# A change to a kernel

A Trainium2 kernel in raw Bass. Each change is traced through the code before it is run; then its result is given, and at the end why.

## The inputs

From the reference program:

~~~python
D_MODEL = 1024
BATCH = 1
SEQ = 512
DEPTH = 1
HG_HEADS = 4
HG_KDIM = 128
HG_VDIM = 128
HG_WIDTH = HG_HEADS * HG_KDIM
HG_CHUNK = 64
ATT_GROUPS = ((128, 1), (512, 4), (2048, 16))
ATT_HEADS_PER_GROUP = 4
ATT_HEAD_DIM = 128
N_ATT_HEADS = ATT_HEADS_PER_GROUP * len(ATT_GROUPS)
ATT_QKV_WIDTH = N_ATT_HEADS * ATT_HEAD_DIM
ATT_WIDTH = ATT_HEADS_PER_GROUP * ATT_HEAD_DIM
ATT_BLOCK = 128
ALIBI_MAX = 8.0
COL_WIDTHS = (HG_WIDTH, HG_WIDTH, HG_HEADS * HG_VDIM, HG_HEADS * HG_VDIM,
              ATT_QKV_WIDTH, ATT_QKV_WIDTH, ATT_QKV_WIDTH, D_MODEL, D_MODEL)
IN_COLS = sum(COL_WIDTHS)
D_FF = 2816
CONV_W = 3
N_MOD = 6
EPS = 1e-6
kernel_name = "hybrid_hgrn2_dilated_attn_convffn_adaln"
_drawn_inputs = setup_inputs
def setup_inputs(seed: int = 0) -> dict:
    key = jax.random.key(seed)
    ks = jax.random.split(key, 18)
    nrm = jax.random.normal
    f32 = jnp.float32
    D = D_MODEL
    return {
        "x": nrm(ks[0], (BATCH, SEQ, D), f32),
        "c": nrm(ks[1], (BATCH, D), f32),
        "w_ada": nrm(ks[2], (DEPTH, D, N_MOD * D), f32) * (0.5 * D ** -0.5),
        "b_ada": nrm(ks[3], (DEPTH, N_MOD * D), f32) * 0.01,
        "g_norm_mix": 1.0 + 0.02 * nrm(ks[4], (DEPTH, D), f32),
        "w_in": nrm(ks[5], (DEPTH, D, IN_COLS), f32) * D ** -0.5,
        "lb_logits": 0.1 * nrm(ks[6], (DEPTH + 1, HG_WIDTH), f32),
        "g_hg_norm": 1.0 + 0.02 * nrm(ks[7], (DEPTH, HG_HEADS, HG_VDIM), f32),
        "w_branch_a": nrm(ks[8], (DEPTH, HG_HEADS * HG_VDIM, D), f32) * (HG_HEADS * HG_VDIM) ** -0.5,
        "w_branch_b": nrm(ks[9], (DEPTH, ATT_WIDTH, D), f32) * ATT_WIDTH ** -0.5,
        "w_out": nrm(ks[10], (DEPTH, D, D), f32) * D ** -0.5,
        "g_norm_ffn": 1.0 + 0.02 * nrm(ks[11], (DEPTH, D), f32),
        "w_up": nrm(ks[12], (DEPTH, D, 2 * D_FF), f32) * D ** -0.5,
        "conv_w": nrm(ks[13], (DEPTH, CONV_W, D_FF), f32) * CONV_W ** -0.5,
        "conv_b": 0.01 * nrm(ks[14], (DEPTH, D_FF), f32),
        "w_down": nrm(ks[15], (DEPTH, D_FF, D), f32) * D_FF ** -0.5,
        "g_final": 1.0 + 0.02 * nrm(ks[16], (D,), f32),
    }
def setup_inputs(seed=0):
    import zlib
    import numpy as np
    out = dict(_drawn_inputs(seed))
    spreads = {}
    factors = {'b_ada': 3.143,
     'g_norm_mix': 4.412,
     'lb_logits': 8.0,
     'g_hg_norm': 7.074,
     'g_norm_ffn': 13.767,
     'conv_b': 39.059,
     'g_final': 8.287}
    for name, (base, spread) in spreads.items():
        noise = np.random.default_rng([zlib.crc32(name.encode()), seed]).standard_normal(out[name].shape)
        drawn = base * np.exp(spread * noise) if base else spread * noise
        out[name] = __import__('jax').numpy.asarray(drawn.astype(out[name].dtype))
    for name, factor in factors.items():
        out[name] = (out[name] * factor).astype(out[name].dtype)
    return out
~~~

## The kernel

This version passes the check below. Parts that the changes do not touch are left out, as marked.

~~~python
from contextlib import ExitStack
import numpy as np
import concourse.bass as bass
from concourse import mybir
F32 = mybir.dt.float32
F32R = mybir.dt.float32r
I8 = mybir.dt.int8
ALU = mybir.AluOpType
ACT = mybir.ActivationFunctionType
AX_X = mybir.AxisListType.X
P = 128
D = 1024
S = 512
KT = D // P
TT = S // P
HEADS = 4
# ... lines 17 to 19 left out
HW = HEADS * 128
GROUPS = ((128, 1), (512, 4), (2048, 16))
NG = len(GROUPS)
# ... lines 23 to 29 left out
PAIRS = 2 * NG
U_HQ, U_HF, U_HI = 0, 2, 4
U_PAIR = 6
U_HG = U_PAIR + 3 * PAIRS
U_GA = U_HG + 2
U_GB = U_GA + 4
U_A = U_GB + 4
U_B = U_A + 2
# ... lines 38 to 41 left out
C_HG, C_AQ = 3 * HW, 4 * HW
C_AK, C_AV = C_AQ + NG * HW, C_AQ + 2 * NG * HW
C_GATES = C_AQ + 3 * NG * HW
LEVELS = 7
SLOT_DIAG = 4
SLOT_LEVEL = 6
SLOT_HVT = 6
# ... lines 49 to 55 stand in the diff
MOD_UNITS = {}
# ... lines 57 to 62 stand in the diff
def score_banks(p):
    return 2 if p // 2 == 0 else 1
def plan_banks():
    uses, table, turn = [0] * 8, {}, {"gemm": 0, "small": 0, "rows": 0, "start": 0, "mod1": 0, "fourth": 0, "turn": 0, "out": 0}
    def use(name, pool):
        banks = {"gemm": (0, 1, 2), "small": (3, 4, 5, 6, 7), "rows": (2,), "start": (3, 4),
# ... lines 69 to 82 left out
    for u in range(U_UP):
# ... lines 84 to 89 left out
        for name in small_products(u):
            use(name, "small")
# ... lines 92 to 101 left out
def tiles_of(u):
# ... lines 103 to 105 left out
    if U_A <= u < U_OUT:
        return 4
    return 2 if u < U_OUT else 0
def small_products(u):
# ... lines 110 to 120 left out
    if u == SLOT_SS:
        names += [("ss", h) for h in range(HEADS)]
    for p in range(PAIRS):
# ... lines 124 to 127 left out
            if pair(p)[2] > 1:
                names += [("V", p, i) for i in range(2)]
            names += [("T", p, hh, j) for hh in range(2) for j in range(score_banks(p))]
# ... lines 131 to 143 stand in the diff
BANKS = plan_banks()
BLOCKS0 = [(0, 0), (1, 0), (1, 1), (2, 1), (2, 2), (3, 2), (3, 3)]
# ... lines 146 to 152 left out
def layer_kernel(nc, x, c, w_ada, b_ada, g_norm_mix, w_in, lb_logits, g_hg_norm, w_branch_a, w_branch_b, w_out,
                 g_norm_ffn, w_up, conv_w, conv_b, w_down, g_final, out):
    with ExitStack() as ctx:
        BASE = 16512
        def at(name, kb, shape, dt=F32):
            return nc.alloc_sbuf_tensor_at(name, shape, dt, offset=BASE + int(kb * KB))
# ... lines 159 to 161 left out
        raw.append(at("w_raw_2", 48, [P, 2048]))
        whi.append(at("w_hi_2", 64, [P, 2048], F32R))
        wlo.append(at("w_lo_2", 72, [P, 2048], F32R))
        h_hi = at("h_hi", 168, [P, KT, S], F32R)
        h_lo = at("h_lo", 184, [P, KT, S], F32R)
        x_in = at("x_in", 0, [P, TT, D])
        xn_in = at("xn_in", 16, [P, TT, D])
# ... lines 169 to 174 left out
        hv = at("hv", 24, [P, TT, HW])
        hv_features = at("hv_features", 104, [P, HEADS, S])
        hk_turned = at("hk_turned", 96, [P, HEADS, 2, P])
# ... lines 178 to 188 stand in the diff
        ya_lo = at("ya_lo", 48, [P, HEADS, S], F32R)
        qa = at("qa", 64, [P, 2, S])
# ... lines 191 to 194 left out
        probT = at("probT", 83, [P, 2, 7 * P])
        og = at("og", 90, [P, NG, HEADS, S])
# ... lines 197 to 202 stand in the diff
        sga = at("sga", 0, [P, KT, S])
        sgb = at("sgb", 16, [P, KT, S])
        m_hi = at("m_hi", 90, [P, KT, S], F32R)
        m_lo = at("m_lo", 32, [P, KT, S], F32R)
        x1 = at("x1", 48, [P, TT, D])
        g1_row = at("g1_row", 72, [P, D])
        g2_row = at("g2_row", 112, [P, D])
        gf_row = at("gf_row", 108, [P, D])
        xn_ffn = at("xn_ffn", 0, [P, TT, D])
# ... lines 212 to 216 left out
        xg = at("xg", 168, [P, TT, D])
        squares = at("squares", 184, [P, TT, D])
# ... lines 219 to 224 left out
        def small(name, cols, rows=P, dt=F32):
            nonlocal off
            t = at(name, off, [rows, cols], dt)
            off += -(-cols * 4 // 32) * 32 / KB
# ... lines 229 to 234 stand in the diff
        dint = at("dint", 119, [P, P], mybir.dt.int32)
        c_rows = small("c_rows", P, KT)
        vec_rows = small("vec_rows", P, N_VEC)
        conv_rows = small("conv_rows", P, 88)
        vec = small("vec", N_VEC)
        convc = small("convc", 88)
        mod = small("mod", 48)
        csig = small("csig", 8)
        csilu = small("csilu", 8)
        lbd = small("lbd", 4)
        lb = small("lb", 4)
        oml = small("oml", 4)
# ... lines 247 to 252 stand in the diff
        rstd = small("rstd", 12)
        nmax = small("nmax", 48)
        ssum = small("ssum", 48)
        mx = small("mx", 8)
        eglast = small("eglast", HEADS * NCHUNK)
        epsc = small("epsc", 1)
        mhalf = small("mhalf", 4)
# ... lines 260 to 262 left out
        def sem(name):
            return ctx.enter_context(nc.semaphore(name))
# ... lines 265 to 301 left out
        ssq_done = sem("ssq_done")
        sig_done = sem("sig_done")
# ... lines 304 to 309 stand in the diff
        wg_out, wg_in = sem("wg_out"), [sem("wg_in_even"), sem("wg_in_odd")]
        mdiff_done, wexp_done, crow_done = sem("mdiff_done"), sem("wexp_done"), sem("crow_done")
# ... lines 312 to 317 stand in the diff
        mean_last = sem("mean_last")
        y_last = {(t, half): sem(f"y_tile{t}_half{half}") for t, half in OUT_HALVES}
        x2_done, y_done, out_done = sem("x2_done"), sem("y_done"), sem("out_done")
        def claim(eng, name):
            b, n = BANKS[name]
            if n:
                eng.wait_ge(free[b], n)
            return bank[b]
        def filled(ins, name):
            ins.then_inc(full[BANKS[name][0]], 1)
        def ready(eng, name):
            b, n = BANKS[name]
            eng.wait_ge(full[b], n + 1)
            return bank[b]
        def release(ins, name):
            ins.then_inc(free[BANKS[name][0]], 1)
        def evacuated(eng, name):
            b, n = BANKS[name]
            eng.wait_ge(free[b], n + 1)
# ... lines 337 to 354 left out
        def unit_source(u):
# ... lines 356 to 362 left out
            if u < U_A:
                return cols_of(w_in, C_GATES + 256 * (u - U_GA))
            if u < U_OUT:
                w, j = (w_branch_a, u - U_A) if u < U_B else (w_branch_b, u - U_B)
# ... lines 367 to 373 left out
        def _(sp):
            def rows(dst, r0, src, n):
                sp.dma_start(dst[r0:r0 + n, :], src).then_inc(vec_in, 16)
            def load_unit(u, src, slot):
                sp.wait_ge(hi_done, u - 1)
# ... lines 379 to 384 stand in the diff
            for t in range(TT):
                sp.dma_start(x_in[:, t, :], x_tok[:, t, :]).then_inc(x_in_s[t], 16)
            def ada_half(j, half):
                ks = slice(4 * half, 4 * half + 4)
                for i in range(2):
                    sp.dma_start(ada[j][:, ks, 256 * i:256 * i + 256],
                                 cols_of(w_ada, D * i + 256 * j)[:, ks, :]).then_inc(ada_in[j][half], 16)
            def first_shares(j):
                for u in range(2):
                    sp.dma_start(raw[u][:, 512 * j:512 * j + 512].rearrange("p (k c) -> p k c", c=256),
# ... lines 395 to 412 left out
            ready(sp, ("mod1", 1))
            sp.dma_start(raw[2][:, :].rearrange("p (k c) -> p k c", c=256), unit_source(2)).then_inc(raw_in[0], 16)
# ... lines 415 to 424 stand in the diff
                    sp.dma_start(wg_dram, m_row[:, :, :]).then_inc(wg_out, 16)
                    sp.wait_ge(wg_out, 16)
                    group_rows(0)
                    ready(sp, ("mod2", max(MOD_UNITS)))
                    group_rows(1)
                if SLOT_BC + 3 < u <= SLOT_BC + 5:
                    h = u - SLOT_BC - 2
                    sp.wait_ge(ybfull_done, h - 1)
                    group_rows(h)
                if u - 1 == MOD_SLOT:
                    ready(sp, ("o", HEADS - 1))
                for n in MOD_UNITS.get(u - 1, ()):
                    if n >= MOD_FIRST + 2:
                        sp.wait_ge(part_done, n - MOD_FIRST - 1)
                    sp.dma_start(ada2[n % 2][:, :, :], cols_of(w_ada, 256 * n)).then_inc(ada2_in[n % 2], 16)
            with sp.Fori(0, FT // 2) as i:
# ... lines 441 to 444 left out
            with sp.Fori(0, FT // 4) as i:
# ... lines 446 to 448 left out
            sp.wait_ge(y_done, 1)
            sp.dma_start(out_tok[:, 0, :], x1[:, 0, :]).then_inc(out_done, 16)
            for t, half in OUT_HALVES:
                cols = slice(512 * half, 512 * half + 512)
                sp.wait_ge(y_last[t, half], 1)
                sp.dma_start(out_tok[:, t, cols], x1[:, t, cols]).then_inc(out_done, 16)
            sp.wait_ge(out_done, 16 * (1 + len(OUT_HALVES)))
        @block.gpsimd
        def _(pool):
# ... lines 458 to 495 left out
            def low_h(k):
                pool.wait_ge(h_hi_done, k + 1)
                pool.tensor_tensor(h_lo[:, k, :], h_part(k), h_hi[:, k, :].bitcast(F32),
                                   ALU.subtract).then_inc(h_lo_done[k], 1)
            def low_h2(half, k):
                pool.wait_ge(h2_hi_done, half * KT + k + 1)
                pool.tensor_tensor(h_lo[:, k, HALF[half]], h2_part(half, k), h_hi[:, k, HALF[half]].bitcast(F32),
                                   ALU.subtract).then_inc(h2_lo_done[half][1], 1)
# ... lines 504 to 516 left out
            def low_share(j, u):
# ... lines 518 to 522 left out
                pool.tensor_tensor(wlo[u][:, cols], raw[u][:, cols], whi[u][:, cols].bitcast(F32),
                                   ALU.subtract).then_inc(lo_share if j < KT // 2 - 1 else lo_done, 1)
# ... lines 525 to 556 left out
            def final_weight(t, cols):
                pool.wait_ge(x2_done, 2 * t + (2 if cols.stop == D else 1))
# ... lines 559 to 574 left out
        def _(act):
            def high_part(slot, landed):
                act.wait_ge(raw_in[slot], landed - 16)
                act.activation(whi[slot][:, :], raw[slot][:, :], ACT.Copy).then_inc(hi_done, 1)
# ... lines 579 to 594 left out
            def first_h(j):
                act.wait_ge(mod1_done, j + 1)
                for k in (2 * j, 2 * j + 1):
# ... lines 598 to 600 left out
                    release(act.activation(h_part(k), b[:, :], ACT.Identity, scale=a1[:, k:k + 1],
                                           bias=mod[:, k:k + 1]), ("xT", 0, k))
                    evacuated(act, ("xT", 0, k))
                    act.activation(h_hi[:, k, :], h_part(k), ACT.Copy).then_inc(h_hi_done, 1)
            def high_share(j, u):
                cols = slice(512 * j, 512 * j + 512)
                act.activation(whi[u][:, cols], raw[u][:, cols],
                               ACT.Copy).then_inc(hi_share if j < KT // 2 - 1 else hi_done, 1)
            act.wait_ge(consts, 1)
            evacuated(act, "cT")
# ... lines 611 to 614 left out
            for t in range(TT - 1):
                act.activation(xn_in[:, t, :], x_in[:, t, :], ACT.Copy, scale=rstd[:, t:t + 1]).then_inc(xn_done[0], 1)
# ... lines 617 to 624 left out
            def small_results(u):
                if u in (SLOT_HVT + 1, SLOT_HVT + 2):
                    for t in range(2 * (u - SLOT_HVT) - 2, 2 * (u - SLOT_HVT)):
                        b = ready(act, ("hvT", t))
                        release(act.activation(hv[:, t, :], b[:, :], ACT.Copy), ("hvT", t))
                if u == SLOT_DIAG:
                    act.wait_ge(f_done, HEADS)
                    act.activation(hp[:, :, :], hp[:, :, :], ACT.Ln).then_inc(logf_done, 1)
                if SLOT_LEVEL <= u < SLOT_LEVEL + LEVELS:
                    level_exp(u - SLOT_LEVEL)
# ... lines 635 to 643 stand in the diff
                        src, dst = (a.rearrange("p (pr two tok) -> p pr two tok", two=2, tok=P)
# ... lines 645 to 650 stand in the diff
                        release(act.activation(o_rs[:, h, :], b[:, :], ACT.Ln, scale=1.0 / 128, bias=epsc[:, :]), ("ss", h))
                    for h in range(HEADS):
                        evacuated(act, ("ss", h))
                        act.activation(o_rs[:, h, :], o_rs[:, h, :], ACT.Exp, scale=-0.5).then_inc(rs_done, 1)
                for p in range(PAIRS):
# ... lines 656 to 658 left out
                    if u == s + 2:
                        if p:
                            ready(act, ("O", p - 1, 1))
# ... lines 662 to 664 left out
                if u == SLOT_KDT:
# ... lines 666 to 676 left out
                    act.activation(m_row[:, :, :], m_row[:, :, :], ACT.Exp).then_inc(wexp_done, 1)
                if SLOT_BC < u <= SLOT_BC + HEADS:
# ... lines 679 to 692 stand in the diff
                dv = dec[:, :, :].rearrange("p h (blk pos tok) -> p (h blk) pos tok", pos=2, tok=half)
                act.wait_ge(d1_done, j + 1)
# ... lines 695 to 708 left out
            def copy_probT(p, hh):
                for j in range(score_banks(p)):
                    b = ready(act, ("T", p, hh, j))
                    n = sum(block_bank(p, i)[0] == j for i in range(len(blocks_of(p)))) * P
                    release(act.activation(probT[:, hh, 3 * P * j:3 * P * j + n], b[:, 0:n], ACT.Copy), ("T", p, hh, j))
            def scatter_o(p, hh):
                g, h0, d = pair(p)
                b = ready(act, ("O", p, hh))
                release(act.activation(og[:, g, h0 + hh, :].rearrange("p (l res) -> p res l", res=d),
                                    b[:, :].rearrange("p (res l) -> p res l", res=d), ACT.Copy), ("O", p, hh))
            def gather_row(dst, name, g):
                d = ORDER[g]
                b = ready(act, (name, g))
                release(act.activation(dst[:, g, :].rearrange("p (l res) -> p res l", res=d),
                                    b[0:HEADS, :].rearrange("p (res l) -> p res l", res=d), ACT.Copy), (name, g))
            def evacuate(u):
# ... lines 725 to 745 left out
                elif U_HG <= u < U_GA:
# ... lines 747 to 752 left out
                    for t in range(2):
                        h = 2 * (u - U_HG) + t
                        act.wait_ge(yfull_done, h + 1)
                        act.activation(ya_hi[:, h, :], yh[:, h, :], ACT.Copy).then_inc(yahi_done, 1)
# ... lines 757 to 763 left out
                elif U_B <= u < U_OUT:
                    if u == U_B:
                        act.wait_ge(yblo_done, HEADS)
                    for t in range(4):
                        f = 4 * (u - U_B) + t
                        act.wait_ge(mfull_done, f + 1)
                        act.activation(m_hi[:, f, :], sgb[:, f, :], ACT.Copy).then_inc(mhi_done, 1)
# ... lines 771 to 794 left out
            def high_pair(half, j):
                k = 2 * j
                act.wait_ge(h2_tmp_done, half * KT // 2 + j + 1)
                act.activation(h_hi[:, k, HALF[half]], h2_part(half, k), ACT.Copy).then_inc(h2_hi_done, 1)
# ... lines 799 to 805 left out
                act.activation(h_hi[:, k, HALF[half]], h2_part(half, k), ACT.Copy).then_inc(h2_hi_done, 1)
# ... lines 807 to 815 left out
            with act.Fori(0, FT // 2) as i:
# ... lines 817 to 827 left out
                for t in range(2):
                    bk, n = BANKS[f"val{t}"]
                    act.wait_ge(free[bk], i + (n + 1))
                    act.activation(act_hi[:, bass.ds(2 * i + t, 1), :].rearrange("p a s -> p (a s)"), gelu[:, t, :],
                                   ACT.Copy).then_inc(ahi_done, 1)
# ... lines 833 to 860 left out
        def _(pe):
            def mm(o, lhsT, rhs, start=True, stop=True, **kw):
                return pe.matmul(o, lhsT, rhs, start=start, stop=stop, **kw)
            def transpose(o, i):
                return pe.transpose(o, i, ident[0:i.shape[0], 0:i.shape[0]])
# ... lines 866 to 921 left out
            def first_two_tiles(u, width):
# ... lines 923 to 930 left out
                if u == U_B:
                    pe.wait_ge(yblo_done, HEADS)
# ... lines 933 to 998 left out
            def small(u):
# ... lines 1000 to 1007 left out
                if u == SLOT_DIAG:
# ... lines 1009 to 1011 left out
                    for h in range(HEADS):
                        b = claim(pe, ("diag", h))
                        for t in range(TT):
# ... lines 1015 to 1017 left out
                            else:
                                ins = mm(b[:, tok], hk[:, h, tok], hq[:, h, tok])
                        filled(ins, ("diag", h))
                if SLOT_LEVEL <= u < SLOT_LEVEL + LEVELS:
# ... lines 1022 to 1024 left out
                    for i in range(2):
                        b = claim(pe, ("lev", j, i))
                        for n in range(4):
                            h, t = 2 * i + n // 2, 2 * (n % 2)
                            ins = mm(b[:, n * P:(n + 1) * P], z[:, h, t * P:(t + 1) * P], z[:, h, (t + 1) * P:(t + 2) * P])
                        filled(ins, ("lev", j, i))
                if u == SLOT_UPD:
                    for t in range(TT):
                        evacuated(pe, ("hvT", t))
                    for c in range(NCHUNK - 1):
                        evacuated(pe, ("kdT", c))
                        b = claim(pe, ("upd", c))
                        for h in range(HEADS):
                            ins = mm(b[:, h * P:(h + 1) * P], kd[:, c, h * P:(h + 1) * P], hv[:, c, h * P:(h + 1) * P])
                        filled(ins, ("upd", c))
                if u == SLOT_O:
                    for c in range(NCHUNK - 1):
                        evacuated(pe, ("upd", c))
                    for i in range(2):
                        evacuated(pe, ("lev", LEVELS - 1, i))
                    for h in range(HEADS):
                        b = claim(pe, ("o", h))
                        for t in range(TT):
                            tok = slice(t * P, (t + 1) * P)
                            mm(b[:, tok], hv[:, t, h * P:(h + 1) * P], scT[:, h, tok], start=t == 0, stop=False,
                               skip_group_check=True)
                        for c in range(1, NCHUNK):
                            tok = slice(c * P, (c + 1) * P)
                            ins = mm(b[:, tok], st[:, c - 1, h * P:(h + 1) * P], zz[0][:, h, tok], start=False,
                                     stop=c == NCHUNK - 1, skip_group_check=True)
# ... lines 1055 to 1063 stand in the diff
                        for t in range(2):
                            evacuated(pe, ("g", s - 2, t))
                            evacuated(pe, ("g", s - 1, t))
                        scores(p)
                    if u == s + 1 and pair(p)[2] > 1:
                        for t in range(2):
                            evacuated(pe, ("g", s, t))
                        for i in range(2):
                            b = claim(pe, ("V", p, i))
# ... lines 1073 to 1075 left out
                            filled(ins, ("V", p, i))
                    if u == s + 1:
                        for hh in range(2):
                            pe.wait_ge(prob_done, 2 * p + hh + 1)
                            bb = [claim(pe, ("T", p, hh, j)) for j in range(score_banks(p))]
                            n_blocks = len(blocks_of(p))
                            for n in range(n_blocks):
                                j, col = block_bank(p, n)
                                ins = transpose(bb[j][:, col:col + P], prob[:, hh, n * P:(n + 1) * P])
                                if n == n_blocks - 1 or block_bank(p, n + 1)[0] != j:
                                    filled(ins, ("T", p, hh, j))
                    if u == s + 2:
                        if pair(p)[2] > 1:
                            for i in range(2):
                                evacuated(pe, ("V", p, i))
                        else:
                            for t in range(4):
                                evacuated(pe, ("g", s, t))
                        for hh in range(2):
                            b = claim(pe, ("O", p, hh))
                            for j in range(score_banks(p)):
                                evacuated(pe, ("T", p, hh, j))
                            blocks = blocks_of(p)
                            for n, (q, k) in enumerate(blocks):
                                first = n == 0 or blocks[n - 1][0] != q
                                last = n == len(blocks) - 1 or blocks[n + 1][0] != q
                                ins = mm(b[:, q * P:(q + 1) * P], va[:, k, hh * P:(hh + 1) * P],
                                         probT[:, hh, n * P:(n + 1) * P], first, last)
# ... lines 1104 to 1110 stand in the diff
                        filled(ins, ("kdT", t))
                if u in (SLOT_STAT, SLOT_STAT + 1):
                    name, src = (("mT", nmax), ("sT", ssum))[u - SLOT_STAT]
                    for g in range(NG):
                        b = claim(pe, (name, g))
                        for q in range(TT):
# ... lines 1117 to 1131 stand in the diff
                        ins = modulation(b, 2 * i, n, part2[n % 4])
                    filled(ins, ("mod2", u - 1))
            def growing_products(j, u):
# ... lines 1135 to 1139 left out
                if j == 0:
                    for t in range(2):
                        claim(pe, ("g", u, t))
                def both_tiles(k, w, a, stop):
                    for t in range(2):
                        o = bank[BANKS["g", u, t][0]]
                        ins = mm(o[:, :], w[:, k, t * P:(t + 1) * P], a[:, k, :], k == 0 and w is parts[0] and a is h_hi, stop,
                                 skip_group_check=True)
                        if stop:
                            filled(ins, ("g", u, t))
# ... lines 1150 to 1232 left out
        def _(dve):
# ... lines 1234 to 1286 left out
            def low_h(k):
                dve.wait_ge(h_hi_done, k + 1)
                tt(h_lo[:, k, :], h_part(k), h_hi[:, k, :].bitcast(F32), ALU.subtract).then_inc(h_lo_done[k], 1)
            def low_h2(half, k):
                dve.wait_ge(h2_hi_done, half * KT + k + 1)
                tt(h_lo[:, k, HALF[half]], h2_part(half, k), h_hi[:, k, HALF[half]].bitcast(F32),
                   ALU.subtract).then_inc(h2_lo_done[half][0], 1)
# ... lines 1294 to 1297 left out
            for j in range(KT // 2):
                pair_sums(j)
                if j == 0:
# ... lines 1301 to 1303 left out
                    tt(lbd[:, :], vec[:, LB:LB + 4], vec[:, LB + 4:LB + 8], ALU.subtract).then_inc(lbd_done, 1)
# ... lines 1305 to 1318 left out
            def small_results(u):
# ... lines 1320 to 1326 left out
                if u - 2 in MOD_UNITS:
                    units = MOD_UNITS[u - 2]
# ... lines 1329 to 1332 left out
                    release(dve.tensor_reduce(mod[:, cols], turned_sums, AX_X, ALU.add), ("mod2", u - 2))
                    evacuated(dve, ("mod2", u - 2))
                    tt(mod[:, cols], mod[:, cols], vec[:, cols], ALU.add).then_inc(mod2_done, 1)
                if u == max(MOD_UNITS) + 2:
                    dve.wait_ge(mod2_done, len(MOD_UNITS))
                    stt(a2[:, :], mod[:, 32:40], 1.0, vec[:, G_FFN:G_FFN + 8], ALU.add, ALU.mult)
                    link(ts(gp[:, 0:8], mod[:, 16:24], 1.0, None, ALU.add))
                    ts(gp[:, 8:16], mod[:, 40:48], 1.0, None, ALU.add).then_inc(gp_done, 1)
                if u == SLOT_DIAG + 1:
                    for h in range(HEADS):
                        b = ready(dve, ("diag", h))
                        release(dve.copy_predicated(scT[:, h, :], diag[:, :], b[:, :]), ("diag", h))
# ... lines 1345 to 1348 left out
                if u == SLOT_KDT:
# ... lines 1350 to 1352 left out
                    tt(dc, pc[:, :, CHUNK - 1:CHUNK].broadcast_to([P, HEADS * NCHUNK, CHUNK]), pc, ALU.subtract).then_inc(kdif_done, 1)
                if u == SLOT_KDT + 1:
                    dve.wait_ge(kdec_done, 1)
                    for t in range(TT - 1):
                        b = ready(dve, ("kdT", t))
# ... lines 1358 to 1367 stand in the diff
                        softmax_max(p, 0)
                    if u == s + 2:
                        if p:
                            ready(dve, ("O", p - 1, 1))
                        if pair(p)[2] > 1:
                            for i in range(2):
                                b = ready(dve, ("V", p, i))
                                release(dve.tensor_copy(va[:, 2 * i:2 * i + 2, :],
                                                     b[:, :].rearrange("p (res e) -> p res e", res=2)), ("V", p, i))
                        for j in range(score_banks(p)):
                            b = ready(dve, ("T", p, 0, j))
                            n = sum(block_bank(p, i)[0] == j for i in range(len(blocks_of(p)))) * P
                            release(dve.tensor_copy(probT[:, 0, 3 * P * j:3 * P * j + n], b[:, 0:n]), ("T", p, 0, j))
                    if u == s + 3:
                        g, h0, d = pair(p)
                        b = ready(dve, ("O", p, 0))
                        release(dve.tensor_copy(og[:, g, h0, :].rearrange("p (l res) -> p res l", res=d),
                                             b[:, :].rearrange("p (res l) -> p res l", res=d)), ("O", p, 0))
                if SLOT_LEVEL <= u < SLOT_LEVEL + LEVELS:
                    level_products(u - SLOT_LEVEL)
                if u == SLOT_KDT:
# ... lines 1389 to 1392 left out
                for p in range(PAIRS):
# ... lines 1394 to 1401 left out
            def level_scores(j):
                half = 1 << j
                dve.wait_ge(masks_done, j + 1)
                for i in range(2):
                    b = ready(dve, ("lev", j, i))
                    src = b[:, :].rearrange("p (n blk pos tok) -> p n blk pos tok", n=4, pos=2, tok=half)
# ... lines 1408 to 1420 left out
            def level_sums(j):
# ... lines 1422 to 1426 left out
                tt(v["d"][:, :, 0, :], total, v["p"][:, :, 0, :], ALU.subtract).then_inc(d1_done, 1)
# ... lines 1428 to 1505 left out
            def merge_groups(h):
# ... lines 1507 to 1513 left out
                tt(yb_lo[:, h, :], og[:, 0, h, :], yb_hi[:, h, :].bitcast(F32), ALU.subtract).then_inc(yblo_done, 1)
# ... lines 1515 to 1521 left out
            def evacuate(u):
# ... lines 1523 to 1536 left out
                elif u < U_PAIR:
                    for t in range(2):
                        h = 2 * (u - U_HI) + t
                        b = ready(dve, ("g", u, t))
                        src, dst = (a.rearrange("p (pr two tok) -> p pr two tok", two=2, tok=P)
# ... lines 1542 to 1559 left out
                elif u < U_GA:
                    for t in range(2):
# ... lines 1562 to 1564 left out
                        release(tt(sgt[:, h % 2, :], b[:, :], sgt[:, h % 2, :], ALU.mult), ("g", u, t))
                        evacuated(dve, ("g", u, t))
                        tt(yh[:, h, :], yh[:, h, :], sgt[:, h % 2, :], ALU.mult).then_inc(yfull_done, 1)
                    for t in range(2):
                        h = 2 * (u - U_HG) + t
                        dve.wait_ge(yahi_done, h + 1)
                        tt(ya_lo[:, h, :], yh[:, h, :], ya_hi[:, h, :].bitcast(F32), ALU.subtract).then_inc(yalo_done, 1)
                elif U_A <= u < U_B:
                    for t in range(4):
                        f = 4 * (u - U_A) + t
                        if t == 0 and u == U_A:
                            for v in range(U_GA, U_A):
                                for i in range(2):
                                    evacuated(dve, ("g", v, i))
                        b = ready(dve, ("g", u, t))
                        release(tt(sga[:, f, :], sga[:, f, :], b[:, :], ALU.mult), ("g", u, t))
                elif U_B <= u < U_OUT:
                    for t in range(4):
                        f = 4 * (u - U_B) + t
                        b = ready(dve, ("g", u, t))
                        release(tt(sgb[:, f, :], sgb[:, f, :], b[:, :], ALU.mult), ("g", u, t))
                        evacuated(dve, ("g", u, t))
                        tt(sgb[:, f, :], sgb[:, f, :], sga[:, f, :], ALU.add).then_inc(mfull_done, 1)
                        if f:
                            merged_low(f - 1)
                    if u == U_OUT - 1:
                        merged_low(KT - 1)
# ... lines 1592 to 1599 stand in the diff
                        for t in range(TT):
                            residual(0, t)
            def residual(c, t):
                gated(c, t)
                added(c, t)
            def gated(c, t):
                b = ready(dve, ("out", c, t))
                link(tt(b[:, :], b[:, :], g1_row[:, 512 * c:512 * c + 512], ALU.mult))
            def added(c, t):
                b, cols = bank[BANKS["out", c, t][0]], slice(512 * c, 512 * c + 512)
                release(tt(x1[:, t, cols], x1[:, t, cols], b[:, :], ALU.add), ("out", c, t))
            def merged_low(f):
                dve.wait_ge(mhi_done, f + 1)
                tt(m_lo[:, f, :], sgb[:, f, :], m_hi[:, f, :].bitcast(F32), ALU.subtract).then_inc(mlo_done, 1)
            def mean_square(t):
                dve.wait_ge(ssp_done, TT + t + 1)
                stt(ssq[:, TT + t:TT + t + 1], ssp[:, 4 * t + 1:4 * t + 2], 1.0 / D, mean0[:, t:t + 1], ALU.mult,
# ... lines 1617 to 1620 left out
            def last_tiles():
                dve.wait_ge(ssp_done, TT)
                link(ts(mean0[:, :], ssp[:, :].rearrange("p (t v) -> p t v", v=4)[:, :, 0], 1.0 / D, EPS, ALU.mult, ALU.add))
# ... lines 1624 to 1627 left out
                xn_again(1, slice(0, D))
# ... lines 1629 to 1646 left out
            for u in range(U_UP):
                small_results(u)
                for n in MOD_UNITS.get(u, ()):
                    dve.wait_ge(ada2_in[n % 2], 16 * ((n - MOD_FIRST) // 2 + 1))
                    if n >= MOD_FIRST + 4:
                        ready(dve, ("mod2", max(v for v in MOD_UNITS if MOD_UNITS[v][0] <= n - 4)))
                    partial_sums(ada2[n % 2], part2[n % 4][:, :])
                evacuate(u)
                if u == SLOT_KDT:
# ... lines 1656 to 1664 left out
            with dve.Fori(0, FT // 2) as i:
# ... lines 1666 to 1680 left out
                for t in range(2):
                    dve.wait_ge(ahi_done, 2 * i + t + 1)
                    hi = act_hi[:, bass.ds(2 * i + t, 1), :].rearrange("p a s -> p (a s)")
# ... lines 1684 to 1691 stand in the diff
            def first_mean(t):
                col = 2 * TT + t
                dve.wait_ge(sq_done, TT + 2 * t + 1)
                link(ts(ssq[:, col:col + 1], ssp[:, 2 * t:2 * t + 1], 1.0 / D, EPS, ALU.mult, ALU.add))
            def full_mean(t):
                col = 2 * TT + t
                dve.wait_ge(sq_done, TT + 2 * t + 2)
                stt(ssq[:, col:col + 1], ssp[:, 2 * t + 1:2 * t + 2], 1.0 / D, ssq[:, col:col + 1], ALU.mult,
# ... lines 1700 to 1705 left out
            for t in range(TT):
                for half in range(2):
                    cols = slice(512 * half, 512 * half + 512)
                    b = ready(dve, ("y", t, half))
                    link(tt(b[:, :], b[:, :], g2_row[:, cols], ALU.mult))
# ... lines 1711 to 1722 left out
def kernel(**inputs):
# ... lines 1724 to 1727 left out
    for name in _INS:
        a = np.ascontiguousarray(inputs[name])
        arrays[f"in_{name}_dram"] = a
        args.append(nc.dram_tensor(f"in_{name}_dram", a.shape, mybir.dt.from_np(a.dtype), kind="ExternalInput").ap())
    shape, dtype = _OUT
    args.append(nc.dram_tensor("out_dram", shape, mybir.dt.from_np(np.dtype(dtype)), kind="ExternalOutput").ap())
# ... lines 1734 to 1736 left out
~~~

## The check

Each version is built for the chip and then run in the instruction-level simulator with its race detector on. The run must end, and the outputs must be finite and agree with the reference within bounds. A version can fail by a data race, a semaphore race, a deadlock, NaN or inf, wrong values, a read of memory that it has not written, or a refusal by the build. The simulator fills memory that was never written with NaN and refuses most reads of bytes that still belong to an earlier tile.

## Change 1, to the kernel above

~~~diff
--- before.py
+++ after.py
@@ -49,7 +49,6 @@
 SLOT_KDT, SLOT_UPD, SLOT_O, SLOT_SS = 13, 14, 15, 16
 SLOT_STAT = U_PAIR + 3 * PAIRS + 2
 SLOT_BC = SLOT_STAT + 3
-SLOT_ROW = U_A
 MOD_FIRST = 8
 OUT_HALVES = ((1, 0), (2, 1), (1, 1), (2, 0), (3, 0), (3, 1))
 MOD_SLOT, MOD_TWICE = 17, (19, 20, 22, 23, 26)
@@ -57,6 +56,7 @@
 for _u in range(MOD_SLOT, MOD_SLOT + 11):
     _n = MOD_FIRST + sum(len(v) for v in MOD_UNITS.values())
     MOD_UNITS[_u] = tuple(range(_n, _n + (2 if _u in MOD_TWICE else 1)))
+SLOT_GATES = max(MOD_UNITS) + 3
 def pair(p):
     g = p // 2
     return g, 2 * (p % 2), ORDER[g]
@@ -131,13 +131,13 @@
         if u == s + 2:
             names += [("O", p, hh) for hh in range(2)]
     if u == SLOT_KDT:
-        names += [("kdT", t) for t in range(TT)]
+        names += [("kdT", t) for t in range(TT - 1)]
     if u == SLOT_STAT:
         names += [("mT", g) for g in range(NG)]
     if u == SLOT_STAT + 1:
         names += [("sT", g) for g in range(NG)]
-    if u in (SLOT_ROW, SLOT_ROW + 1):
-        names += [("row", u - SLOT_ROW, i) for i in range(2)]
+    if u == SLOT_GATES:
+        names.append("gates")
     if u - 1 in MOD_UNITS:
         names.append(("mod2", u - 1))
     return names
@@ -178,11 +178,13 @@
         dec = at("dec", 32, [P, HEADS, S])
         zz = [at("z0", 40, [P, HEADS, S]), at("z1", 48, [P, HEADS, S])]
         scT = at("scT", 56, [P, HEADS, S])
-        kd = at("kd", 8, [P, TT, HW])
+        kd = at("kd", 8, [P, TT - 1, HW])
         st = at("st", 16, [P, NCHUNK - 1, HW])
         o_sb = at("o_sb", 8, [P, HEADS, S])
         o_sq = at("o_sq", 48, [P, HEADS, S])
         o_rs = at("o_rs", 0, [P, HEADS, S])
+        sq_hi = at("sq_hi", 56, [P, HEADS, S], F32R)
+        sq_lo = at("sq_lo", 40, [P, HEADS, S], F32R)
         yh = at("yh", 32, [P, HEADS, S])
         sgt = at("sgt", 56, [P, 2, S])
         ya_hi = at("ya_hi", 40, [P, HEADS, S], F32R)
@@ -197,6 +199,7 @@
         m_row = at("m_row", 32, [HEADS, NG, S])
         s_row = at("s_row", 56, [HEADS, NG, S])
         wg = [at("wg_even", 114, [P, NG, S]), at("wg_odd", 84, [P, NG, S])]
+        gates_dram = nc.dram_tensor("gates", (2 * KT, P), F32, kind="Internal").ap()
         wg_dram = nc.dram_tensor("group_weights", (HEADS, NG, S), F32, kind="Internal").ap()
         yb_hi = at("yb_hi", 64, [P, HEADS, S], F32R)
         yb_lo = at("yb_lo", 76, [P, HEADS, S], F32R)
@@ -229,6 +232,7 @@
             return t
         ident = small("ident", P)
         ones = small("ones", P)
+        ones_r = small("ones_r", P, dt=F32R)
         dist0 = small("dist0", 2 * P)
         dist1 = small("dist1", P)
         dist2 = small("dist2", P)
@@ -247,6 +251,7 @@
         a1 = small("a1", 8)
         a2 = small("a2", 8)
         gp = small("gp", 16)
+        gates = small("gates", P, 2 * KT)
         ssq = small("ssq", 12)
         ssp = small("ssp", 16)
         mean0 = small("mean0", 4)
@@ -304,6 +309,7 @@
         f_done, logf_done = sem("f_done"), sem("logf_done")
         d1_done, e_done, z_done, p_done = sem("d1_done"), sem("e_done"), sem("z_done"), sem("p_done")
         eg_done, kdif_done, ke_done, kdec_done = sem("eg_done"), sem("kdif_done"), sem("ke_done"), sem("kdec_done")
+        sqhi_done, sqlo_done = sem("sqhi_done"), sem("sqlo_done")
         osq_done, rs_done, yfull_done, yahi_done, yalo_done = (
             sem("osq_done"), sem("rs_done"), sem("yfull_done"), sem("yahi_done"), sem("yalo_done"))
         nmax_done, prob_done = sem("nmax_done"), sem("prob_done")
@@ -312,6 +318,8 @@
         ybfull_done, ybhi_done, yblo_done = sem("ybfull_done"), sem("ybhi_done"), sem("yblo_done")
         mfull_done, mhi_done, mlo_done = sem("mfull_done"), sem("mhi_done"), sem("mlo_done")
         gp_done = sem("gp_done")
+        gates_out = sem("gates_out")
+        gate_in = [sem(f"gate_in{w}") for w in range(2)]
         conv0_done, tap_done, gelu_done, ahi_done, alo_done = (
             sem("conv0_done"), sem("tap_done"), sem("gelu_done"), sem("ahi_done"), sem("alo_done"))
         xg_done = sem("xg_done")
@@ -379,6 +387,9 @@
                 sp.wait_ge(lo_done, u - 1)
                 width = src.shape[2]
                 sp.dma_start(raw[slot][:, :].rearrange("p (k c) -> p k c", c=width), src).then_inc(raw_in[slot], 16)
+            def gate_row(w):
+                src = gates_dram[KT * w:KT * (w + 1), :].rearrange("(a k) p -> a (k p)", a=1)
+                sp.dma_start((g1_row, g2_row)[w][:, :], src.broadcast_to([P, D])).then_inc(gate_in[w], 16)
             def group_rows(h):
                 sp.dma_start(wg[h % 2][:, :, :], wg_dram[h:h + 1].broadcast_to([P, NG, S])).then_inc(wg_in[h % 2], 16)
             sp.dma_start(c_rows[:, :], c.rearrange("b (k p) -> (b k) p", p=P)).then_inc(c_in, 16)
@@ -415,10 +426,17 @@
             for u in range(U_UP):
                 if u >= 3:
                     load_unit(u, unit_source(u), u % 2)
+                if u == SLOT_GATES + 4:
+                    evacuated(sp, "gates")
+                    sp.dma_start(gates_dram, gates[:, :]).then_inc(gates_out, 16)
+                    sp.wait_ge(gates_out, 16)
+                    ready(sp, ("O", PAIRS - 1, 1))
+                    gate_row(0)
                 if u == U_B + 2:
                     ready(sp, ("g", U_B - 1, 3))
                     sp.wait_ge(yblo_done, HEADS)
                     sp.dma_start(x1[:, :, :], x_tok).then_inc(x_again, 16)
+                    gate_row(1)
                     sp.dma_start(gf_row[:, :], g_final.rearrange("(a d) -> a d", a=1).broadcast_to([P, D])).then_inc(gf_in, 16)
                 if u == SLOT_BC + 3:
                     sp.wait_ge(crow_done, 1)
@@ -635,9 +653,6 @@
                 if u == SLOT_KDT:
                     act.wait_ge(kdif_done, 1)
                     act.activation(dec[:, :, :], dec[:, :, :], ACT.Exp).then_inc(ke_done, 1)
-                if u == SLOT_KDT + 1:
-                    b = ready(act, ("kdT", TT - 1))
-                    release(act.activation(kd[:, TT - 1, :], b[:, :], ACT.Copy), ("kdT", TT - 1))
                 if u == SLOT_O + 1:
                     for h in range(HEADS):
                         b = ready(act, ("o", h))
@@ -645,6 +660,9 @@
                                     for a in (b[:, :], o_sb[:, h, :]))
                         act.activation(dst[:, :, 0, :], src[:, :, 0, :], ACT.Copy)
                         release(act.activation(dst[:, :, 1, :], src[:, :, 1, ::-1], ACT.Copy), ("o", h))
+                    for h in range(HEADS):
+                        act.wait_ge(osq_done, h + 1)
+                        act.activation(sq_hi[:, h, :], o_sq[:, h, :], ACT.Copy).then_inc(sqhi_done, 1)
                 if u == SLOT_SS + 1:
                     for h in range(HEADS):
                         b = ready(act, ("ss", h))
@@ -679,14 +697,9 @@
                     h = u - SLOT_BC - 1
                     act.wait_ge(ybfull_done, h + 1)
                     act.activation(yb_hi[:, h, :], og[:, 0, h, :], ACT.Copy).then_inc(ybhi_done, 1)
-                if u in (SLOT_ROW + 1, SLOT_ROW + 2):
-                    w = u - SLOT_ROW - 1
-                    if w == 1:
-                        act.wait_ge(yblo_done, HEADS)
-                    for i in range(2):
-                        b = ready(act, ("row", w, i))
-                        row = (g1_row, g2_row)[w]
-                        release(act.activation(row[:, 512 * i:512 * i + 512], b[:, :], ACT.Copy), ("row", w, i))
+                if u == SLOT_GATES + 1:
+                    b = ready(act, "gates")
+                    release(act.activation(gates[:, :], b[0:2 * KT, 0:P], ACT.Copy), "gates")
             def level_exp(j):
                 half = 1 << j
                 pv = hp[:, :, :].rearrange("p h (blk pos tok) -> p (h blk) pos tok", pos=2, tok=half)
@@ -1055,9 +1068,11 @@
                         filled(ins, ("o", h))
                 if u == SLOT_SS:
                     for h in range(HEADS):
-                        pe.wait_ge(osq_done, h + 1)
                         b = claim(pe, ("ss", h))
-                        filled(mm(b[:, :], ones[:, :], o_sq[:, h, :]), ("ss", h))
+                        pe.wait_ge(sqhi_done, h + 1)
+                        mm(b[:, :], ones_r[:, :], sq_hi[:, h, :], True, False)
+                        pe.wait_ge(sqlo_done, h + 1)
+                        filled(mm(b[:, :], ones_r[:, :], sq_lo[:, h, :], False, True), ("ss", h))
                 for p in range(PAIRS):
                     s = U_PAIR + 3 * p + 2
                     if u == s:
@@ -1104,7 +1119,7 @@
                             filled(ins, ("O", p, hh))
                 if u == SLOT_KDT:
                     pe.wait_ge(kdec_done, 1)
-                    for t in range(TT):
+                    for t in range(TT - 1):
                         b = claim(pe, ("kdT", t))
                         for h in range(HEADS):
                             ins = transpose(b[:, h * P:(h + 1) * P], zz[1][:, h, t * P:(t + 1) * P])
@@ -1117,15 +1132,10 @@
                             col = (g * TT + q) * HEADS
                             ins = transpose(b[0:HEADS, q * P:(q + 1) * P], src[:, col:col + HEADS])
                         filled(ins, (name, g))
-                if u in (SLOT_ROW, SLOT_ROW + 1):
-                    w = u - SLOT_ROW
+                if u == SLOT_GATES:
                     pe.wait_ge(gp_done, 1)
-                    for i in range(2):
-                        b = claim(pe, ("row", w, i))
-                        for k in range(4):
-                            n = 8 * w + 4 * i + k
-                            ins = transpose(b[:, k * P:(k + 1) * P], gp[:, n:n + 1].broadcast_to([P, P]))
-                        filled(ins, ("row", w, i))
+                    b = claim(pe, "gates")
+                    filled(transpose(b[0:2 * KT, 0:P], gp[:, :]), "gates")
                 if u - 1 in MOD_UNITS:
                     b = claim(pe, ("mod2", u - 1))
                     for i, n in enumerate(MOD_UNITS[u - 1]):
@@ -1358,10 +1368,14 @@
                         release(dve.tensor_copy(kd[:, t, :], b[:, :]), ("kdT", t))
                 if u == SLOT_UPD + 1:
                     states()
+                    dve.tensor_copy(ones_r[:, :], ones[:, :])
                 if u == SLOT_O + 1:
                     for h in range(HEADS):
                         evacuated(dve, ("o", h))
                         tt(o_sq[:, h, :], o_sb[:, h, :], o_sb[:, h, :], ALU.mult).then_inc(osq_done, 1)
+                    for h in range(HEADS):
+                        dve.wait_ge(sqhi_done, h + 1)
+                        tt(sq_lo[:, h, :], o_sq[:, h, :], sq_hi[:, h, :].bitcast(F32), ALU.subtract).then_inc(sqlo_done, 1)
                 for p in range(PAIRS):
                     s = U_PAIR + 3 * p + 2
                     if u == s + 1:
@@ -1592,8 +1606,7 @@
                 elif u >= U_OUT and (u - U_OUT) % 2:
                     if u == U_OUT + 1:
                         dve.wait_ge(x_again, 16)
-                        for i in range(2):
-                            evacuated(dve, ("row", 0, i))
+                        dve.wait_ge(gate_in[0], 16)
                     if u == U_UP - 1:
                         last_tiles()
                     else:
@@ -1684,8 +1697,7 @@
                     lo = act_lo[:, bass.ds(2 * i + t, 1), :].rearrange("p a s -> p (a s)")
                     tt(lo, gelu[:, t, :], hi.bitcast(F32), ALU.subtract).then_inc(alo_done, 1)
             dve.wait_ge(gf_in, 16)
-            for i in range(2):
-                evacuated(dve, ("row", 1, i))
+            dve.wait_ge(gate_in[1], 16)
             def mean(t):
                 first_mean(t)
                 full_mean(t)
~~~

### Trace

1. The hunks in order.
- Constants: `SLOT_ROW` goes; `SLOT_GATES = max(MOD_UNITS) + 3`.
- `small_products`: three `kdT` uses instead of four, one `"gates"` use instead of four `row` uses.
- SBUF: `kd` shrinks to 8..14 KB; new `sq_hi` at 56..64 and `sq_lo` at 40..48; `ones_r` and `gates` join the small area; DRAM tensor `gates`.
- Semaphores: `sqhi_done`, `sqlo_done`, `gates_out`, two `gate_in`.
- SP: `gate_row`, a DRAM round trip at `SLOT_GATES + 4`, `gate_row(1)` at `U_B + 2`.
- ACT: the `kdT` 3 copy and row copies go; `sq_hi` and `gates` copies come.
- PE: `ss` becomes two F32R matmuls; three `kdT`; one gates transpose.
- DVE: `ones_r` copy, `sq_lo` subtraction, `gate_in` waits for the row waits.

2. Slot numbers. `U_HG` = 6+18 = 24, `U_GA` = 26, `U_GB` = 30, `U_A` = 34, `U_B` = 36, and two units of four tiles give `U_OUT` = 38. `MOD_UNITS` covers 17..27, so `SLOT_GATES` = 30 and SP acts at 34. `gp` is made by DVE at slot 29, transposed by PE at 30, copied by ACT at 31.

3. `kd`. Are only three chunks read? `for c in range(NCHUNK - 1)` reads `kd[:, c, ...]`. `st` has `NCHUNK - 1` entries and the `o` loop reaches token blocks `c*P` over 512 tokens, so `NCHUNK` is 4 and c is 0, 1, 2. DVE writes t = 0..2 in `range(TT - 1)`. Chunk 3 was never consumed. The removed ACT `ready` carried order for ACT, but ACT's next write there, `o_sb` at 8, follows `ready(act, ("o", h))`, which PE fills after `upd`. Closed.

4. Bank plan. Dropping one `kdT` makes a later small use wait on an earlier predecessor, if the hidden pool is a rotation. With banks 3..7 at slot 14 the sequence O0, O1, k0, k1, k2, upd0 makes upd0 wait on O0 rather than O1. Names are consumed in PE order: pairs, then `kdT`; the gates use stands before `mod2` in both lists, and slot 30 has no `mod2` use (28 is the last). A string key is already used by `evacuated(act, "cT")`. The body of `use` is left out.

5. Could `sq_hi` overwrite `scT` (same bytes 56..64) while PE reads it? ACT runs the entire loop `for h in range(HEADS): b = ready(act, ("o", h))` before its first `sq_hi` write. All four `o` products have then completed, including every `scT` and `zz[0]` read. DVE's `scT` writes precede PE's through `evacuated(pe, ("lev", ...))`. Closed.

6. `sq_lo` lies over `zz[0]`. DVE writes it after `sqhi_done`, hence after the same four `ready` waits. `o_sq` at 48..56 is separate from both. Later writers: `sgt` at 56 and `ya_hi` at 40 (slot 24 on) come after ACT's `ready(act, ("ss", h))`, and the fill is attached to the second matmul, so both squares have been read. `ada2`'s address is left out; it is loaded up to SP slot 28, while `ya_hi` and `sgt` are live from 24, so passing code leaves no room for it at 40 or 56.

7. Can slot 16 deadlock? DVE issues four `osq_done`, each after ACT's copy of head h. ACT then waits `osq_done` 1..4 and gives `sqhi_done` 1..4; DVE waits those and gives `sqlo_done` 1..4; PE waits both per head. ACT and DVE need nothing from the `ss` matmuls inside these loops. PE's `claim` now precedes the wait; a bank held by a slot-15 `T` use is released in the pair code after these loops, which do not wait on `ss`. No cycle.

8. `ones_r` has no semaphore of its own: `dve.tensor_copy(ones_r[:, :], ones[:, :])` at slot 15. What orders PE's read? DVE's later `tt(o_sq...)` increments `osq_done`, ACT follows, then PE waits `sqhi_done`. The Trainium skill's PSUM page calls VectorE's queue strict FIFO, and its VectorE page says the next op does not start until the pipe empties. That page warns that the drain is no visibility fence for a dependent read on the same engine; here the reader is another engine, behind a semaphore from a later instruction's completion, with `evacuated(dve, ("o", h))` waits between. Ordered.

9. Matmul operands and values. `ones_r`, `sq_hi` and `sq_lo` are all F32R, each produced by an instruction that writes F32R. The two calls are `True, False` then `False, True` on one bank with 512 fp32 columns. High plus residual keeps the square's precision and ones are exact. ACT's Ln reads the same sum as before.

10. Gates transpose. `gp` is [128, 16]; the output `b[0:16, 0:128]` matches, with a 128 by 128 identity. PE waits `gp_done`; the ACT copy reads 16 rows into a [16, 128] tile. Row 8w+k, element p is `gp[p, 8w+k]`, and `"(a k) p -> a (k p)"` puts it at column 128k+p, the same place the old code did with 512i+128k.

11. DRAM trip. `evacuated(sp, "gates")` precedes the store, `sp.wait_ge(gates_out, 16)` precedes the loads. The skill's DMA page requires exactly that wait for a dependent DMA. Each `gate_in` gets one increment of 16. Nothing SP loads after slot 34 is needed by PE 30 or ACT 31.

12. `g1_row`, 72..76, is now written by a DMA. Who held those bytes? `qa` takes 64..68 and `probT` starts at 83; `ka`, `va` and `prob` lie between in left-out lines. Two 4 KB tiles and a 7 KB `prob` would fill 68..83 exactly, putting `va` at 72. PE reads `va` in the `O` products, and `ready(sp, ("O", PAIRS - 1, 1))` is the last of them. `yb_hi` ends at 72 and `yb_lo` starts at 76. DVE waits `gate_in[0]` before its first `gated`. Closed on that layout.

13. `g2_row`, 112..116, overlaps the end of `og` (90..114) and the start of `wg_even` (114..120). `gate_row(1)` stands after `sp.wait_ge(yblo_done, HEADS)`, and DVE's last `yblo_done` follows its merges in order. The removed ACT wait on `yblo_done` remains in `evacuate` at `U_B`, before `m_hi`. DVE waits `gate_in[1]` before the last scaling.

14. Space: the small area grows by 1024 bytes. Its start is left out, so no total can be formed. The name `"gates"` is given to both an SBUF tile and a DRAM tensor; the Trainium skill does not say whether a shared name matters. Both remain unclosed build risks, not findings.

15. Weighing. No fault follows from the printed lines. The riskiest new accesses are the `g1_row` DMA, closed by `ready(sp, ("O", PAIRS - 1, 1))`, and `sq_hi` over `scT`, closed by ACT's four `ready` waits. The remaining doubt is a build refusal over space or the repeated name. The forecast is that the version passes.

Verdict before the run: it passes the check (chance of passing: 69 in 100).

### Result

The version passed the check. It also gave the right result on a Trainium2 chip.

## Why change 1 passed

A near version failed with a data race:

~~~text
RaceCondition: Single-core race (core 0)
READ(gates_148) without proper synchronization with prior op WRITE(gates_148) which is Activation instruction #216, but this READ is only synchronized with Activation instructions through #215. The current op is SDMA packets on HWDGE queue of SP (qSPDynamicHW) engines 0,1,2,3,4,5,6,7,8,9,10,11,12,13,14,15 (#89 on engine 0).
Prior Instruction I-1148 : ACT Activation wait:S[gates_done]>=1 out=[dt.float32@gates_148_set:[[128, 16], [1, 1]]] in=[dt.float32@gates_148_set:[[128, 16], [1, 1]], 0, 1, 0] func=ActivationFunctionType.Copy  update:S[bank_free3]++1
[cut]
~~~

From that version to this one:

~~~diff
--- before.py
+++ after.py
@@ -319,5 +319,5 @@
         mfull_done, mhi_done, mlo_done = sem("mfull_done"), sem("mhi_done"), sem("mlo_done")
         gp_done = sem("gp_done")
-        gates_done, gates_out = sem("gates_done"), sem("gates_out")
+        gates_out = sem("gates_out")
         gate_in = [sem(f"gate_in{w}") for w in range(2)]
         conv0_done, tap_done, gelu_done, ahi_done, alo_done = (
@@ -428,5 +428,5 @@
                     load_unit(u, unit_source(u), u % 2)
                 if u == SLOT_GATES + 4:
-                    sp.wait_ge(gates_done, 1)
+                    evacuated(sp, "gates")
                     sp.dma_start(gates_dram, gates[:, :]).then_inc(gates_out, 16)
                     sp.wait_ge(gates_out, 16)
@@ -700,7 +700,5 @@
                 if u == SLOT_GATES + 1:
                     b = ready(act, "gates")
-                    act.activation(gates[:, :], b[0:2 * KT, 0:P], ACT.Copy).then_inc(gates_done, 1)
-                    act.wait_ge(gates_done, 1)
-                    release(act.activation(gates[:, 0:1], gates[:, 0:1], ACT.Copy), "gates")
+                    release(act.activation(gates[:, :], b[0:2 * KT, 0:P], ACT.Copy), "gates")
             def level_exp(j):
                 half = 1 << j
~~~

The riskiest new step is the DRAM round trip of the gates: SP reads SBUF bytes that ACT has just written. It holds because ACT now writes `gates` once, and that copy carries the increment: `release(act.activation(gates[:, :], b[0:2 * KT, 0:P], ACT.Copy), "gates")`. SP executes `evacuated(sp, "gates")` before the store, so it waits for `free[b]` to reach n + 1. The deciding rule, that an engine-attached increment fires on completion, is on the skill's PSUM page. The same bank's next use cannot have added to that count earlier, since `claim` waits for the previous release.

The near version shows what this prevents. Its full copy incremented `gates_done`. ACT then waited for it and copied `gates[:, 0:1]` onto itself, with the release on that second copy. SP waited only for `gates_done`, so nothing ordered its DMA read against the second write. The message names this pair: the prior write is Activation instruction #216 (I-1148), which waits `S[gates_done]>=1` and updates `S[bank_free3]`, while the DMA read is synchronized only through #215.

After the store, `sp.wait_ge(gates_out, 16)` orders the two row loads, as the skill's DMA page requires for a dependent DMA.

The trace in hindsight. The forecast was right. Step 11 decided it by naming `evacuated(sp, "gates")` before the store and `gates_out` before the loads; it did not quote the single `release` copy that gives the wait its meaning, and step 15 ranked other accesses as riskier.

Step 4 is false in "at slot 14 the sequence O0, O1, k0, k1, k2, upd0": `SLOT_KDT` is 13 and pair 1's O uses also fall at 13 (s = 11, s + 2), so of the uses in that sequence only `upd0` is at 14.

Step 4 also assumed a rotating bank pool, and step 12 guessed the layout of 68 to 83 KB; both rest on left-out lines. The pass settles step 14's build doubts, the 1024 added bytes and the shared name `gates`. It settles the simulator's view of those layouts, and the chip result was right as well.

To carry over. When a DMA exports a buffer that an engine has written, check that the DMA's wait can be met only after the last instruction before it that writes the bytes it reads has completed, not after an earlier one.
